# A change to a kernel

A Trainium2 kernel in raw Bass. Each change is traced through the code before it is run; then its result is given, and at the end why.

## The inputs

From the reference program:

~~~python
D_MODEL = 1024
BATCH = 1
SEQ = 512
DEPTH = 2
CHUNK = 64
N_MIXERS = 2
EPS = 1e-6
MLA_HEADS = 8
QK_NOPE = 128
QK_ROPE = 64
V_HEAD = 128
Q_LORA = 384
KV_LORA = 256
ROPE_THETA = 10000.0
Q_BLOCK = 128
SSM_WIDTH = D_MODEL
SSM_GROUP = 16
SSM_GROUPS = SSM_WIDTH // SSM_GROUP
SSM_STATE = 64
DT_MIN = 1e-3
DT_MAX = 1e-1
D_FF = 2816
CONV_W = 3
N_MLA_LAYERS = (DEPTH + 1) // 2
N_SSM_LAYERS = DEPTH // 2
kernel_name = "hybrid_mla_s5_convffn_stream_encoder"
~~~

The reference program's inputs, by name, type and shape:

~~~text
x: float32 [1, 512, 1024]
positions: int32 [1, 512]
mla_w_a: float32 [1, 1024, 704]
mla_g_q: float32 [1, 384]
mla_g_kv: float32 [1, 256]
mla_w_uq: float32 [1, 384, 1536]
mla_w_ukv: float32 [1, 256, 2048]
mla_w_o: float32 [1, 1024, 1024]
ssm_w_in: float32 [1, 1024, 1024]
ssm_lambda_re: float32 [1, 64, 64]
ssm_lambda_im: float32 [1, 64, 64]
ssm_log_dt: float32 [1, 64]
ssm_b_re: float32 [1, 64, 64, 16]
ssm_b_im: float32 [1, 64, 64, 16]
ssm_c_re: float32 [1, 64, 16, 64]
ssm_c_im: float32 [1, 64, 16, 64]
ssm_d: float32 [1, 1024]
ssm_w_glu: float32 [1, 1024, 2048]
ffn_w_up: float32 [2, 1024, 5632]
ffn_conv_w: float32 [2, 3, 5632]
ffn_conv_b: float32 [2, 5632]
ffn_w_down: float32 [2, 2816, 1024]
g_mix: float32 [2, 1024]
g_ffn: float32 [2, 1024]
g_final: float32 [1024]
~~~

## The kernel

This version passes the check below. Parts that the changes do not touch are left out, as marked.

~~~python
from contextlib import ExitStack
import numpy as np
import concourse.bass as bass
from concourse import mybir
P = 128
D, S, DEPTH = 1024, 512, 2
KD = D // P
TT = S // P
EPS = 1e-6
CHUNK = 64
HEADS, NOPE, ROPE, VH = 8, 128, 64, 128
Q_LORA, KV_LORA = 384, 256
# ... lines 13 to 20 left out
LQ = S // 64
NK = S // LQ
NJ = KD
# ... lines 24 to 26 left out
RH = 3
# ... lines 28 to 38 left out
FR = mybir.dt.float32r
# ... lines 40 to 48 left out
FIRST = {}
# ... lines 50 to 52 left out
    FIRST[_n] = _b
    _b += _c
    PHASE_OF += [_n] * _c
NBLOCKS = _b
# ... lines 57 to 76 left out
UNIT_END.update({FIRST["uq"] + _c: 2 * HEADS + 2 * _c + 2 for _c in range(6)})
def _bank(b):
    n = PHASE_OF[b]
    i = b - FIRST[n]
    if n == "wa":
        return (0, 1, 6, 7, 4, 5)[i]
# ... lines 83 to 89 stand in the diff
        return (4, 7)[i]
    if b < FIRST["win"]:
        return (0, 1, 7)[(b - FIRST["wo"] - 2) % 3]
    return (7, 0, 1)[(b - FIRST["up10"]) % 3]
BANK = [_bank(b) for b in range(NBLOCKS)]
def bank_free(b):
    return max([WA_READ.get(c, nth(c)) for c in range(b) if BANK[c] == BANK[b]], default=0)
TILE0, SQ0 = {}, {}
_b = 0
for _n, _c in [("x", 8), ("c", 5), ("o", 8), ("n_wo", 8), ("h00", 8), ("h01", 8), ("h02", 6), ("n_dn02", 8),
               ("y", 8), ("n_glu", 8), ("h10", 8), ("h11", 8), ("h12", 6)]:
    TILE0[_n] = _b
    _b += _c
_b = 0
for _n, _c in [("x", 8), ("c", 5), ("n_wo", 8), ("n_dn02", 8), ("n_glu", 8), ("n_dn12", 8)]:
    SQ0[_n] = _b
    _b += _c
NORMS = ["x", "kv", "q", "n_wo", "n_dn02", "n_glu", "n_dn12"]
SQ_END = {"x": 8, "kv": 8 + KKV, "q": 13, "n_wo": 21, "n_dn02": 29, "n_glu": 37, "n_dn12": 45}
WIDTH = {"q": Q_LORA, "kv": KV_LORA}
FFN0 = range(FIRST["wo"], FIRST["win"])
# ... lines 111 to 115 left out
for _b in FFN0:
# ... lines 117 to 121 left out
    for _o in OPS_AT[_b]:
        if _o % MAT_OPS == MAT_OPS // 2 - 1:
            SPILL_AT[_b + 5] = ("O", _o // MAT_OPS)
        if _o % MAT_OPS == MAT_OPS - 1:
            _n = max(_b + 3, FIRST["up00"])
            while _n - FIRST[PHASE_OF[_n]] < 2:
                _n += 1
            MAT_AT[_n] = _o // MAT_OPS
# ... lines 130 to 136 stand in the diff
assert len(TURN_AT) == 2 * len(TURN_PIECES) and all(any(_o % 3 == 0 for _o in OPS_AT[_b]) for _b in TURN_AT)
def build(nc, d):
    ctx = ExitStack()
    with ctx:
        base = [(nc.sbuf_base + 63) // 64 * 64]
# ... lines 142 to 149 left out
        def sem(name):
            return ctx.enter_context(nc.semaphore(name))
        X = keep("X", [P, KD, S])
        g_at = base[0]
        GH = keep("GH", [P, KD, S], FR)
        GL = keep("GL", [P, KD, S], FR)
        ah_at = base[0]
        AH = keep("AH", [P, KD, S], FR)
        al_at = base[0]
        AL = keep("AL", [P, KD, S], FR)
        RAW = [keep(f"RAW{i}", [P, 8 * P]) for i in range(RW)]
        WH = [keep(f"WH{i}", [P, 8 * P], FR) for i in range(RH)]
        WL = [keep(f"WL{i}", [P, 8 * P], FR) for i in range(RH)]
# ... lines 163 to 171 left out
        STD = keep("STD", [P, TT])
# ... lines 173 to 205 left out
        FB, _ = place("FB", [P, S], F32, q_at + 2048 * 5)
        SSKV, _ = place("SSKV", [P, S], F32, q_at + 2048 * 4)
# ... lines 208 to 217 left out
        WARM, _ = place("WARM", [P, S], F32, at)
# ... lines 219 to 246 left out
        BRE, _ = place("BRE", [P, NQ, C], F32, gm_at)
        BIM, _ = place("BIM", [P, NQ, C], F32, gm_at + 2048)
        KP, at = place("KP", [P, C, 2 * LQ - 1], F32, at)
        KT, at = place("KT", [P, LQ, C * LQ], F32, at)
        U2, XR, XI, UB, Y2, YB, RT = ([None, None] for _ in range(7))
        U2 = [None] * 3
        TM, O2 = [None] * NJ, [None] * NJ
# ... lines 254 to 274 left out
        VAL, _ = place("VAL", [P, S], F32, A0)
        SIG, _ = place("SIG", [P, S], F32, A0 + 2048)
        bank = [ctx.enter_context(nc.psum_tensor(f"bank{i}", [P, S], F32)) for i in range(8)]
        OD = nc.dram_tensor("od_scratch", (NJ, P, 2, QJ * C * LQ), F32, kind="Internal").ap()
        KD_ = nc.dram_tensor("kd_scratch", (NJ, P, LQ, C * LQ), F32, kind="Internal").ap()
        UD = nc.dram_tensor("ud_scratch", (NJ, P, LQ, NK), F32, kind="Internal").ap()
        TD = nc.dram_tensor("td_scratch", (3, P, P), F32, kind="Internal").ap()
        YD = nc.dram_tensor("yd_scratch", (NJ, P, LQ, NK), F32, kind="Internal").ap()
        s_raw = [sem(f"raw{i}_loaded") for i in range(RW)]
        s_hi, s_lo, s_mm, s_ev = sem("w_hi"), sem("w_lo"), sem("block_done"), sem("bank_read")
        s_rawh, s_hih, s_loh = [sem("raw0_half"), sem("raw1_half")], sem("w_hi_half"), sem("w_lo_half")
        s_thi, s_act = sem("tile_hi"), sem("tile_lo")
        s_sq, s_ss = sem("squared"), sem("sq_summed")
        s_st, s_std, s_dg, s_bc, s_rstd = sem("stat"), sem("std"), sem("diag"), sem("bcast"), sem("rstd")
        s_x = [sem(f"x{k}_loaded") for k in range(KD)]
        s_par, s_tab, s_pos, s_const = sem("gain_loaded"), sem("tables_loaded"), sem("pos_loaded"), sem("const_made")
        s_sml, s_ang, s_trig = sem("lambda_loaded"), sem("angles"), sem("trig")
        s_ra, s_cs, s_tdw, s_tdr = sem("rotary_angles"), sem("rotary_trig"), sem("trig_written"), sem("trig_spread")
        s_tv, s_fb, s_un, s_uh = sem("latent_squares"), sem("factor_copied"), sem("unit_done"), sem("unit_hi")
        s_read = {"kq": sem("kq_read"), "v": sem("v_read"), "r": sem("rope_read")}
        s_rq, s_rh, s_qr = sem("rope_turned"), sem("rope_hi"), sem("rope_halves")
        s_den, s_b, s_bb, s_neg = sem("ssm_den"), sem("B_loaded"), sem("B_made"), sem("C_negated")
        s_swp = [sem("even_halves_swapped"), sem("odd_halves_swapped")]
        s_sc, s_mx, s_p, s_pn, s_pt, s_ptc, s_pv = (sem(n) for n in (
            "scores", "row_max", "exps", "probs", "probs_t", "probs_t_copied", "pv"))
        s_c, s_cv, s_sg, s_h = (sem(n) for n in ("tap2", "conv", "gate", "hidden"))
        s_spar, s_pw, s_wk, s_wcs = sem("s5_loaded"), sem("powers"), sem("turn_powers"), sem("turns")
        s_O, s_G, s_bbk, s_et, s_etc = sem("O"), sem("G"), sem("BBK"), sem("ET"), sem("ET_copied")
        s_kp, s_k0, s_kt, s_kw, s_ow = sem("KP"), sem("K0"), sem("KT"), sem("kd_written"), sem("od_written")
        s_tmr, s_or = [sem(f"TM{j}_loaded") for j in range(NJ)], [sem(f"O{j}_loaded") for j in range(NJ)]
        s_uw, s_ur = sem("ud_written"), [sem(f"U{i}_loaded") for i in range(3)]
        s_rt, s_E, s_X, s_Y, s_g = sem("RT"), sem("E"), sem("states"), sem("Y"), sem("gelu")
        s_yw, s_yr = sem("yd_written"), [sem("YB0_loaded"), sem("YB1_loaded")]
        s_sig = sem("sigmoid")
        s_fin, s_out = sem("final"), sem("out_written")
        s_lh, s_xh, s_sqh, s_ssh, s_mh, s_sdh, s_rch, s_bch, s_xg = (sem(n) for n in (
# ... lines 311 to 322 stand in the diff
                for j in LAST3 for h in range(2)}
        HALF_W = (slice(0, 4 * P), slice(4 * P, 8 * P))
        block = ctx.enter_context(nc.Block())
        def gain(kind, k):
            g0 = {"mix0": 0, "mix1": KD, "ffn0": 2 * KD, "ffn1": 3 * KD, "final": 4 * KD,
                  "q": 5 * KD, "kv": 5 * KD + KQ}[kind]
            return GAIN[:, g0 + k:g0 + k + 1]
        def span(name):
            return range(FIRST[name], FIRST[name] + BLOCKS[name])
        def cmaj(dram):
            return bass.AP(dram.tensor, dram.offset, [[NK, P], [C * LQ * NK, GJ], [1, NK]])
        @block.sync
        def _(sp):
            def load(b):
                if b >= NBLOCKS:
                    return
                name = PHASE_OF[b]
                if b >= RW:
                    sp.wait_ge(s_lo, b - RW + 1)
                n = UNITS[name] * P
                sp.dma_start(RAW[b % RW][:, :n], d["w_" + name][b - FIRST[name]]).then_inc(s_raw[b % RW], 16)
            def load_half(b, h):
                sp.dma_start(RAW[b][:, HALF_W[h]], d["w_wa"][b][:, HALF_W[h]]).then_inc((s_rawh if h == 0 else s_raw)[b], 16)
            def x_in(k):
                sp.dma_start(X[:, k, :], d["x"][k]).then_inc(s_x[k], 16)
# ... lines 348 to 385 left out
            def swap(k):
                if k == 0:
                    sp.wait_ge(s_ev, WA_READ[5])
# ... lines 389 to 397 left out
            for b in range(4, FIRST["win"] + 4):
                load(b)
# ... lines 400 to 413 left out
            def u_out(j):
                sp.wait_ge(s_ev, nth(FIRST["win"] + j))
                sp.dma_start(UD[j], UB[j % 2][:]).then_inc(s_uw, 16)
            def u_in(j):
                if j >= 3:
# ... lines 419 to 427 stand in the diff
                sp.wait_ge(s_yw, 16 * (j + 1))
                sp.dma_start(YB[j % 2][:], YD[j]).then_inc(s_yr[j % 2], 16)
            def lags_in(j):
                k = KD_[j]
                sp.wait_ge(s_kw, 16 * (j + 1))
                if j in PLACE_FREE:
                    sp.wait_ge(s_Y, PLACE_FREE[j])
                sp.dma_start(TM[j][:], bass.AP(k.tensor, k.offset, [[C * LQ, P], [C * LQ * P, GJ], [1, C * LQ]])
                             ).then_inc(s_tmr[j], 16)
            sp.wait_ge(s_act, TILE0["h02"] + THIRDS[2][1])
            for j in (0, 1, 6):
                lags_in(j)
# ... lines 440 to 462 stand in the diff
                    sp.wait_ge(s_fin, len(PARTS) * h + i + 1)
                    sp.dma_start(d["out"][k:e, :, HALF[h]].rearrange("k p s -> p k s"), X[:, k:e, HALF[h]]
                                 ).then_inc(s_out, 16)
            sp.wait_ge(s_out, 16 * 2 * len(PARTS))
        @block.scalar
        def _(act):
            act_ = nc.scalar.activation
            def hi(b):
                if b >= NBLOCKS:
# ... lines 472 to 478 stand in the diff
                elif b >= RH:
                    act.wait_ge(s_mm, nth(b - RH))
                act_(w_hi(b)[:, :n], RAW[b % RW][:, :n], ACT.Copy).then_inc(s_hi, 1)
            def std(norm):
                act.wait_ge(s_st, NORMS.index(norm) + 1)
                if norm in ("kv", "q"):
                    act.wait_ge(s_tv, NORMS.index(norm))
                act_(STD[:], MSQ[:] if norm in ("kv", "q") else bank[2][:, 0:TT], ACT.Sqrt, bias=EPST[:, 0:1],
                     scale=1.0 / WIDTH.get(norm, D)).then_inc(s_std, 1)
# ... lines 488 to 490 left out
            def x_hi(k):
                act.wait_ge(s_x[k], 16)
                act_(GH[:, k, :], X[:, k, :], ACT.Identity, scale=gain("mix0", k)).then_inc(s_thi, 1)
            def x_square(k):
                if k >= 2:
                    act.wait_ge(s_ss, k - 1)
                square(X[:, k, :], SQ[k % 2], "x", k)
            def latent_square(b, j, used):
                act.wait_ge(s_mm, nth(b))
                act.wait_ge(s_ss, used)
                square(bank[BANK[b]][:], SQ[j], "c", b)
            def latent_hi(b, j):
                act.wait_ge(s_ev, WA_READ[b])
                act_(AH[:, b, :], CT[j][:], ACT.Copy).then_inc(s_thi, 1)
            def factor(norm, dst):
                act.wait_ge(s_bc, NORMS.index(norm) + 1)
                act_(dst[:], bank[3][:], ACT.Copy).then_inc(s_fb, 1)
            def hi_half(b, h):
                act.wait_ge((s_rawh if h == 0 else s_raw)[b], 16)
                act_(WH[b][:, HALF_W[h]], RAW[b][:, HALF_W[h]], ACT.Copy).then_inc(s_hih if h == 0 else s_hi, 1)
# ... lines 511 to 553 left out
            act_(NSIN[:], TRIG[1][:], ACT.Copy, scale=-1.0).then_inc(s_cs, 1)
# ... lines 555 to 557 left out
            def unit_hi(u):
# ... lines 559 to 561 left out
                if kind == "k":
                    act_(KH[:, i, :], src, ACT.Copy).then_inc(s_uh, 1)
                elif kind == "n":
                    act_(QH[:, i, :], src, ACT.Copy).then_inc(s_uh, 1)
                elif kind == "v":
                    b, t = i // TT, i % TT
                    act_(V[:, t, 512 * b:512 * b + 512], src, ACT.Copy).then_inc(s_read["v"], 1)
                else:
                    if i >= 2:
                        act.wait_ge(s_qr, i - 1)
                    act_(RAWR[(i + 1) % 3][:], src, ACT.Copy).then_inc(s_read["r"], 1)
            def key_rope_hi():
                act.wait_ge(s_rq, 1)
                act_(KR1[:], RAWR[0][:], ACT.Copy).then_inc(s_rh, 1)
            def rope_hi(r, parts=(0, 1)):
# ... lines 577 to 580 left out
                if 1 in parts:
                    act_(QRS[64:128, 2 * r + 1, :], t[64:128, :], ACT.Copy).then_inc(s_rh, 1)
# ... lines 583 to 666 left out
            def next_tile(key, kind, j, b):
                act.wait_ge(s_ev, nth(b))
                if kind != "final":
                    act_(GH[:, j, :], X[:, j, :], ACT.Identity, scale=gain(kind, j)).then_inc(s_thi, 1)
                square(X[:, j, :], SQ[j % 2], key, j)
                if kind == "final":
                    act_(X[:, j, :], X[:, j, :], ACT.Identity, scale=gain(kind, j)).then_inc(s_xg, 1)
            for j, b in enumerate(span("wo")):
                act.wait_ge(s_mm, nth(b))
# ... lines 676 to 679 left out
            def block_rows(j):
                if j >= 1:
                    act.wait_ge(s_et, j)
                for r, t in enumerate((BBR, BBI)):
                    for gi in range(2):
                        rows = slice(64 * gi, 64 * gi + 64)
                        m = act_(BBK[rows, r, :, C * gi:C * gi + C], t[rows, QJ * j:QJ * j + QJ, :], ACT.Copy)
                m.then_inc(s_bbk, 1)
            def matrices_out(j):
# ... lines 689 to 693 left out
                act_(KP[:, :, LQ:], bank[6][:, 0:P].rearrange("p (c s) -> p c s", s=LQ)[:, :, 0:LQ - 1],
                     ACT.Copy).then_inc(s_etc, 1)
            def lags_out(j):
# ... lines 697 to 702 left out
                act_(KT[:].rearrange("p t (c s) -> p t c s", s=LQ), lags, ACT.Copy).then_inc(s_kt, 1)
# ... lines 704 to 710 left out
            def ffn(l, done):
# ... lines 712 to 716 left out
                for t, (f0_, n) in enumerate(THIRDS):
# ... lines 718 to 721 left out
                    def hid(i):
                        act.wait_ge(s_h, h0 + i + 1)
                        act_(AH[:, i, :], HH[:], ACT.Copy).then_inc(s_thi, 1)
                    for i in range(n):
                        for p in range(2):
                            b = FIRST[f"up{l}{t}"] + 2 * i + p
                            c = 2 * h0 + 2 * i + p
                            act.wait_ge(s_mm, nth(b))
# ... lines 730 to 732 left out
                            act.wait_ge(s_ev, nth(b))
# ... lines 734 to 742 left out
                    for j, b in enumerate(span(f"dn{l}{t}")):
# ... lines 744 to 746 left out
                        act.wait_ge(s_mm, nth(b))
# ... lines 748 to 754 left out
            def final_squares(h):
                for i, j in enumerate(LAST3):
# ... lines 757 to 761 left out
                    act_(SQ[j % 2][:, HALF[h]], X[:, j, HALF[h]], ACT.Square).then_inc(s_sqh, 1)
                    if j < KD - 1:
                        act_(X[:, j, HALF[h]], X[:, j, HALF[h]], ACT.Identity, scale=gain("final", j)).then_inc(s_xg, 1)
            def final_std(h):
                act.wait_ge(s_mh, h + 1)
                act_(STD[:, 2 * h:2 * h + 2], bank[2 + 2 * h][:, 0:2], ACT.Sqrt, bias=EPST[:, 0:1],
                     scale=1.0 / D).then_inc(s_sdh, 1)
            ffn(0, ("n_wo", "n_dn02", "mix1"))
            std("n_dn02")
            def decay(j):
                if j >= 2:
                    act.wait_ge(s_X, j - 1)
                else:
                    act.wait_ge(s_k0, NJ + 1 + 1)
                act_(RT[j % 2][:, :, 1:], small["r8"][:, QJ * j:QJ * j + QJ].unsqueeze(2).broadcast_to(
                    [P, QJ, NK - 1]), ACT.Copy).then_inc(s_rt, 1)
            def gelu(j):
                act.wait_ge(s_Y, j + 1)
                if j >= 2:
                    act.wait_ge(s_yw, 16 * (j - 1))
                for gi in range(2):
# ... lines 783 to 811 stand in the diff
                act_(SIG[:], bank[BANK[b]][:], ACT.Sigmoid).then_inc(s_sig, 1)
                next_tile("n_glu", "ffn1", i, b)
            ffn(1, ("n_glu", "n_dn12", "final"))
            act_(STD[:], STD[:], ACT.Sqrt)
            for h in range(2):
# ... lines 817 to 820 left out
            nc.scalar.dma_start(d["out"][k:e, :, HALF[1]].rearrange("k p s -> p k s"), X[:, k:e, HALF[1]]).then_inc(s_out, 16)
        @block.vector
        def _(dve):
            v = nc.vector
            def lo(b):
                if b >= NBLOCKS:
                    return
                n = UNITS[PHASE_OF[b]] * P
                dve.wait_ge(s_hi, b + 1)
                v.tensor_tensor(w_lo(b)[:, :n], RAW[b % RW][:, :n], w_hi(b)[:, :n].bitcast(F32),
                                ALU.subtract).then_inc(s_lo, 1)
            def add_square(key, j, ss=None, first=False):
# ... lines 833 to 837 left out
                else:
                    dve.wait_ge(s_ss, n)
                    v.tensor_tensor(ss[:], ss[:], SQ[j % 2][:], ALU.add).then_inc(s_ss, 1)
            def rstd_cols(norm, col):
                dve.wait_ge(s_std, NORMS.index(norm) + 1)
# ... lines 843 to 851 left out
            def rstd_copy(norm, dst):
                dve.wait_ge(s_bc, NORMS.index(norm) + 1)
                v.tensor_copy(dst[:], bank[3][:]).then_inc(s_rstd, 1)
                v.drain()
            def rstd(norm, dst, col):
                dve.wait_ge(s_std, NORMS.index(norm) + 1)
                v.reciprocal(col[:], STD[:]).then_inc(s_dg, 1)
# ... lines 859 to 878 left out
            def x_lo(k):
                dve.wait_ge(s_thi, k + 1)
                v.scalar_tensor_tensor(out=GL[:, k, :], in0=X[:, k, :], scalar=gain("mix0", k),
                                       in1=GH[:, k, :].bitcast(F32), op0=ALU.mult, op1=ALU.subtract).then_inc(s_act, 1)
            def lo_half(b, h):
                dve.wait_ge(s_hih if h == 0 else s_hi, b + 1)
                v.tensor_tensor(WL[b][:, HALF_W[h]], RAW[b][:, HALF_W[h]], WH[b][:, HALF_W[h]].bitcast(F32),
                                ALU.subtract).then_inc(s_loh if h == 0 else s_lo, 1)
# ... lines 887 to 903 left out
            def latent(b, j, factor):
                g = gain("kv", b) if b < KKV else gain("q", b - KKV)
                dve.wait_ge(s_fb, factor)
                if b >= KKV:
                    dve.wait_ge(s_act, TILE0["c"] + b - 1)
                v.scalar_tensor_tensor(out=CT[j][:], in0=bank[BANK[b]][:], scalar=g, in1=FB[:],
                                       op0=ALU.mult, op1=ALU.mult).then_inc(s_ev, 1)
            def latent_lo(b, j):
                dve.wait_ge(s_thi, TILE0["c"] + b + 1)
                v.tensor_tensor(AL[:, b, :], CT[j][:], AH[:, b, :].bitcast(F32), ALU.subtract).then_inc(s_act, 1)
            def mean_square(norm):
                c0 = TT * NORMS.index(norm)
                dve.wait_ge(s_st, NORMS.index(norm) + 1)
# ... lines 917 to 920 left out
            v.tensor_tensor(SSKV[:], SQ[0][:], SQ[1][:], ALU.add).then_inc(s_ss, 2)
# ... lines 922 to 950 left out
            def unit_lo(u):
                kind, i = unit_kind(u)
                hi_, lo_ = (KH, KL) if kind == "k" else (QH, QL)
# ... lines 954 to 971 left out
            def rope_lo(r, parts=(0, 1)):
                t = RAWR[(r + 1) % 3]
                dve.wait_ge(s_rh, r + 2)
                for i in parts:
                    rows, other = (slice(0, 64), slice(64, 128)) if i == 0 else (slice(64, 128), slice(0, 64))
# ... lines 977 to 1143 left out
            def turn_op(i):
                c, o = divmod(i, 2)
                n, q0, nq = TURN_PIECES[c]
                sl, ks = slice(q0, q0 + nq), slice(1, n)
# ... lines 1148 to 1174 left out
            for j, b in enumerate(span("wo")):
                dve.wait_ge(s_mm, nth(b))
# ... lines 1177 to 1182 left out
            def ffn(l, done):
                rstd(done[0], RSTD, RCOL)
                for t, (f0_, n) in enumerate(THIRDS):
# ... lines 1186 to 1190 left out
                    def hidden_lo(i):
                        dve.wait_ge(s_thi, hk + i + 1)
                        v.tensor_tensor(AL[:, i, :], HH[:], AH[:, i, :].bitcast(F32), ALU.subtract).then_inc(s_act, 1)
                    for i in range(n):
                        for p in range(2):
                            b = FIRST[f"up{l}{t}"] + 2 * i + p
                            c = 2 * h0 + 2 * i + p
                            dve.wait_ge(s_mm, nth(b))
                            v.tensor_tensor(Z[p][:, 2:S + 2], bank[BANK[b]][:], RSTD[:], ALU.mult).then_inc(s_ev, 1)
# ... lines 1200 to 1221 left out
                    for j, b in enumerate(span(f"dn{l}{t}")):
# ... lines 1223 to 1225 left out
                        dve.wait_ge(s_mm, nth(b))
# ... lines 1227 to 1234 left out
            def final_add(j, h):
                dve.wait_ge(s_lh, 3 * h + j - (KD - 3) + 1)
                v.tensor_tensor(X[:, j, HALF[h]], bank[LAST[j, h]][:, HALF[h]], X[:, j, HALF[h]], ALU.add).then_inc(s_xh, 1)
            def final_sum(j, h):
# ... lines 1239 to 1242 left out
                v.tensor_tensor(SS[:, HALF[h]], SS[:, HALF[h]], SQ[j % 2][:, HALF[h]], ALU.add).then_inc(s_ssh, 1)
            def final_factor(h):
                dve.wait_ge(s_sdh, h + 1)
                v.reciprocal(RCOL[:, 2 * h:2 * h + 2], STD[:, 2 * h:2 * h + 2]).then_inc(s_rch, 1)
# ... lines 1247 to 1265 left out
            def u_out(j):
                b = FIRST["win"] + j
                dve.wait_ge(s_mm, nth(b))
                if j >= 2:
                    dve.wait_ge(s_uw, 16 * (j - 1))
                v.tensor_tensor(UB[j % 2][:], bank[BANK[b]][:].rearrange("p (k s) -> p s k", s=LQ),
                                RSTD[:].rearrange("p (k s) -> p s k", s=LQ), ALU.mult).then_inc(s_ev, 1)
            def states(j):
                p = j % 2
                n = QJ * NK
                sh = [P, 2, n]
                wc, ws = (t[:, QJ * j:QJ * j + QJ, :].rearrange("p q k -> p (q k)").unsqueeze(1).broadcast_to(sh)
                          for t in (WC, WS))
                rt = RT[p][:].rearrange("p q k -> p (q k)")
                e = bank[2 + p][:].rearrange("p (r n) -> p r n", r=2)
                q = "p (q k) -> p q k"
                if j == 0:
                    dve.wait_ge(s_wcs, 1)
                dve.wait_ge(s_E, j + 1)
                v.drain()
                v.tensor_tensor(SA[:], e, wc, ALU.mult)
                v.tensor_tensor(SB[:], e, ws, ALU.mult)
                v.drain()
                v.tensor_tensor(SE[:, 0], SA[:, 0], SB[:, 1], ALU.add)
                v.tensor_tensor(SE[:, 1], SA[:, 1], SB[:, 0], ALU.subtract)
                v.drain()
                dve.wait_ge(s_rt, j + 1)
                for r in range(2):
                    v.tensor_tensor_scan(SA[:, r], rt, SE[:, r], 0.0, ALU.mult, ALU.add)
                v.drain()
                v.tensor_tensor(SE[:], SA[:], wc, ALU.mult)
                v.tensor_tensor(SB[:], SA[:], ws, ALU.mult)
                v.drain()
                if j >= 2:
                    dve.wait_ge(s_Y, j - 1)
                v.tensor_tensor(XR[p][:, :, 1:], SE[:, 0].rearrange(q, k=NK), SB[:, 1].rearrange(q, k=NK), ALU.subtract)
                v.tensor_tensor(XI[p][:, :, 1:], SB[:, 0].rearrange(q, k=NK), SE[:, 1].rearrange(q, k=NK),
# ... lines 1303 to 1339 stand in the diff
            v.drain()
            ffn(1, ("n_glu", "n_dn12", "final"))
            final_add(KD - 3, 0)
            final_sum(KD - 3, 0)
            final_add(KD - 2, 0)
# ... lines 1345 to 1359 left out
        def _(pool):
# ... lines 1361 to 1403 left out
            tt(f["t3"], f["t1"], f["t2"], ALU.add).then_inc(s_ang, 1)
# ... lines 1405 to 1437 left out
            for k in range(LQ):
# ... lines 1439 to 1448 left out
            while 2 * n < NK:
# ... lines 1450 to 1453 left out
            def fetch(j):
                g.dma_start(O2[j][:], OD[j].rearrange("p r (q n) -> p r q n", q=QJ)).then_inc(s_or[j], 16)
            pool.wait_ge(s_ow, 16 * NJ)
            pool.wait_ge(s_et, NJ)
            pool.wait_ge(s_act, TILE0["h02"] + THIRDS[2][1])
            for j in (0, 1, 6):
# ... lines 1460 to 1466 stand in the diff
                fetch(j)
        @block.tensor
        def _(pe):
            mm = nc.tensor.matmul
            def unit(b, u, hi_, lo_, k, start, stop, out=None):
                out = bank[BANK[b]][:] if out is None else out
                wh, wl = w_hi(b)[:, u * P:(u + 1) * P], w_lo(b)[:, u * P:(u + 1) * P]
                mm(out, wh, hi_[:, k, :], start=start, stop=False)
                mm(out, wh, lo_[:, k, :], start=False, stop=False)
                return mm(out, wl, hi_[:, k, :], start=False, stop=stop)
            def ready(b):
                pe.wait_ge(s_lo, b + 1)
                if bank_free(b) > 0:
                    pe.wait_ge(s_ev, bank_free(b))
            def stats(norm, ss=None):
                ss = ss or SS
                c0 = {"kv": TT, "q": 2 * TT}.get(norm, 0)
                pe.wait_ge(s_ss, SQ_END[norm])
                for t in range(TT):
                    for r0 in range(0, P, 32):
                        m = mm(bank[2][r0:r0 + 32, c0 + t:c0 + t + 1], ss[:, t * P + r0:t * P + r0 + 32], ONES[:, 0:1],
                               start=True, stop=True)
                m.then_inc(s_st, 1)
            def spread_column(out, t):
                return mm(out[:, t * P:(t + 1) * P], RCOL[:, t:t + 1].broadcast_to([P, P]), IDENT[:], start=True, stop=True)
            def bcast(norm):
                pe.wait_ge(s_dg, NORMS.index(norm) + 1)
                if norm.startswith("n_"):
                    for t in range(TT):
                        m = spread_column(bank[3], t)
# ... lines 1497 to 1503 stand in the diff
                    pe.wait_ge(s_act, tile0 + HEADS - 1)
                for k in range(n - 1):
                    if name != "wo":
                        pe.wait_ge(s_act, tile0 + k + 1)
                    unit(B, k, hi_, lo_, k, k == 0, False)
                def second(k):
                    if k == 0:
                        ready(B + 1)
                    return unit(B + 1, k, hi_, lo_, k, k == 0, k == n - 1)
                for k in range(ahead):
                    second(k)
                pe.wait_ge(s_act, tile0 + n)
                unit(B, n - 1, hi_, lo_, n - 1, False, True).then_inc(s_mm, 1)
                if norm:
# ... lines 1518 to 1524 stand in the diff
                    ready(B + 2)
# ... lines 1526 to 1531 stand in the diff
                ready(b)
                for k in range(n):
                    m = unit(b, k, hi_, lo_, k, k == 0, k == n - 1)
                m.then_inc(s_mm, 1)
            pe.wait_ge(s_const, 1)
            for _ in range(4):
                mm(bank[3][:], ONES[:], WARM[:], start=True, stop=True)
            def some(b, ks):
                if 0 in ks and b < 2:
                    pe.wait_ge(s_loh, b + 1)
                elif 0 in ks or (4 in ks and b < 2):
                    ready(b)
                for k in ks:
                    if b == 0:
                        pe.wait_ge(s_act, TILE0["x"] + k + 1)
                    m = unit(b, k, GH, GL, k, k == 0, k == KD - 1)
                if KD - 1 in ks:
                    m.then_inc(s_mm, 1)
# ... lines 1550 to 1569 left out
            def unit_free(u):
# ... lines 1571 to 1574 left out
                elif UNIT_BANK[u] == 4:
                    pe.wait_ge(s_ev, WA_READ[4])
                else:
                    pe.wait_ge(s_ev, WA_READ[{0: 0, 1: 1, 5: 5}[UNIT_BANK[u]]])
            def project(u):
# ... lines 1580 to 1582 left out
                if kind == "k":
                    b = FIRST["ukv"] + 2 * (i // 4)
                    pe.wait_ge(s_lo, b + 1)
                    if u == 0:
                        pe.wait_ge(s_act, TILE0["c"] + KKV)
# ... lines 1588 to 1598 left out
                else:
# ... lines 1600 to 1602 left out
                    if c == 0:
                        pe.wait_ge(s_act, TILE0["c"] + KKV + KQ)
# ... lines 1605 to 1618 left out
            def scores(n):
# ... lines 1620 to 1636 left out
                mm(out, QRS[:, h, qs], KR2[h % 2][:, :N], start=False, stop=True).then_inc(s_sc, 1)
# ... lines 1638 to 1648 left out
            def pv(h, kbs):
                if 0 in kbs:
# ... lines 1651 to 1656 left out
                    if h >= 2:
                        pe.wait_ge(s_act, TILE0["o"] + h - 1)
# ... lines 1659 to 1663 left out
            pe.wait_ge(s_ev, 6)
# ... lines 1665 to 1673 left out
            def heads(i, ks):
                for h in ks:
                    pe.wait_ge(s_act, TILE0["o"] + h + 1)
                    m = unit(WO + i, h, AH, AL, h, h == 0, h == KD - 1)
                if KD - 1 in ks:
                    m.then_inc(s_mm, 1)
# ... lines 1680 to 1746 left out
            def final_sums(h):
# ... lines 1748 to 1750 left out
                for t, rows, cols in tiles:
                    mm(bank[2 + 2 * h][rows, t:t + 1], SS[:, cols], ONES[:, 0:1], start=(t == 0), stop=False,
                       skip_group_check=True)
                pe.wait_ge(s_sqh, 3 * h + 3)
                for t, rows, cols in tiles:
                    m = mm(bank[2 + 2 * h][rows, t:t + 1], SQ[1][:, cols], ONES[:, 0:1], start=False, stop=True,
                           skip_group_check=True)
# ... lines 1758 to 1763 left out
            ffn(0, "n_wo", TILE0["n_wo"])
            def inputs(j):
                pe.wait_ge(s_ur[j % 3], 16 * (j // 3 + 1))
                if j == 0:
                    pe.wait_ge(s_etc, NJ)
                if j >= 2:
                    pe.wait_ge(s_X, j - 1)
                for q in range(QJ):
                    for r in range(2):
                        for gi in range(2):
                            rows = slice(64 * gi, 64 * gi + 64)
                            c0 = (QJ * r + q) * NK
                            m = mm(bank[2 + j % 2][rows, c0:c0 + NK], ET[:, j, r, q, rows], U2[j % 3][:, 2 * q + gi, :],
                                   start=True, stop=True)
                m.then_inc(s_E, 1)
            def outputs_of_inputs(j):
                p = j % 2
                pe.wait_ge(s_tmr[j], 16)
                if j == 1:
                    pe.wait_ge(s_ev, nth(FIRST["win"] + 2))
                if j >= 2:
# ... lines 1785 to 1840 stand in the diff
                last_half(j, 0, range(6))
            last_half(KD - 3, 1, range(4))
            final_sums(0)
            last_half(KD - 3, 1, range(4, 6))
            last_half(KD - 2, 1, range(2))
            final_spread(0)
# ... lines 1847 to 1850 left out
def kernel(**inp):
# ... lines 1852 to 1857 left out
    def blocks(w, n=P):
# ... lines 1859 to 1886 left out
    glu = a["ssm_w_glu"][0].reshape(D, 2, KD, P).transpose(0, 2, 1, 3).reshape(D, 2 * D)
# ... lines 1888 to 1910 left out
~~~

## The check

Each version is built for the chip and then run in the instruction-level simulator with its race detector on. The run must end, and the outputs must be finite and agree with the reference within bounds. A version can fail by a data race, a semaphore race, a deadlock, NaN or inf, wrong values, a read of memory that it has not written, or a refusal by the build. The simulator fills memory that was never written with NaN and refuses most reads of bytes that still belong to an earlier tile.

## Change 1, to the kernel above

~~~diff
--- before.py
+++ after.py
@@ -83,7 +83,7 @@
     if n == "win":
         return 7 if i == 2 else (0, 1)[(i + (i > 2)) % 2]
     if n == "glu":
-        return (1, 0, 2)[i % 3]
+        return (1, 0, 2, 4, 5, 6)[i % 6]
     if n in ("uq", "ukv"):
         return None
     if n == "wo" and i < 2:
@@ -130,7 +130,7 @@
             SPILL_AT[_n + 6] = ("K", _o // MAT_OPS)
 SWAP_AT = {FIRST["uq"] + 1: 0, FIRST["uq"] + 4: 1, FIRST["uq"] + 5: 2, FIRST["wo"]: 3, FIRST["wo"] + 1: 4}
 PLACE_FREE = {3: 1, 5: 2, 7: 4}
-LAGS_AT = {2: 4, 3: 3, 4: 5, 6: 7}
+LAGS_AT = {3: 3, 4: 5, 6: 7}
 assert _i == MAT_OPS * NJ and len(MAT_AT) == NJ and len(SPILL_AT) == 2 * NJ
 TURN_PIECES = [(2, 0, NQ), (4, 0, NQ), (8, 0, NQ), (16, 0, NQ), (32, 0, NQ // 2), (32, NQ // 2, NQ // 2)]
 TURN_AT = {_b: _n for _n, _b in enumerate([FIRST[_p] + _c for _p in ("dn00", "dn01") for _c in range(1, 7)])}
@@ -311,12 +311,16 @@
             "last_block_half", "last_x_half", "last_square_half", "sums_half", "stat_half", "final_std_half", "factor_half",
             "factor_spread_half", "x_weighted"))
         HALF = (slice(0, S // 2), slice(S // 2, S))
-        SPARE = FIRST["glu"] + 3
-        SPARE_H, SPARE_L = (t[:, KD - 2:KD, :].rearrange("p a s -> p (a s)") for t in (GH, GL))
+        SPARE = {FIRST["glu"] + 3: KD - 2, FIRST["glu"] + 4: KD - 4}
         def w_hi(b):
-            return SPARE_H if b == SPARE else WH[b % RH][:]
+            if b in SPARE:
+                return GH[:, SPARE[b]:SPARE[b] + 2, :].rearrange("p a s -> p (a s)")
+            return WH[b % RH][:]
         def w_lo(b):
-            return SPARE_L if b == SPARE else WL[b % RH][:]
+            if b in SPARE:
+                return GL[:, SPARE[b]:SPARE[b] + 2, :].rearrange("p a s -> p (a s)")
+            return WL[b % RH][:]
+        COLUMN_TILES = (slice(0, 64), slice(64, 128))
         PARTS = ((0, 3), (3, 5), (5, 7), (7, 8))
         LAST3 = range(KD - 3, KD)
         LAST = {(j, h): (BANK[NBLOCKS - KD + j] if h == 0 else 6 if j == KD - 3 else BANK[NBLOCKS - KD + j - 1])
@@ -419,9 +423,6 @@
                     sp.wait_ge(s_Y, j - 2)
                 sp.wait_ge(s_uw, 16 * (j + 1))
                 sp.dma_start(U2[j % 3][:], cmaj(UD[j])).then_inc(s_ur[j % 3], 16)
-            def y_out(j):
-                sp.wait_ge(s_g, j + 1)
-                sp.dma_start(cmaj(YD[j]), Y2[j % 2][:]).then_inc(s_yw, 16)
             def y_in(j):
                 if j >= 2:
                     sp.wait_ge(s_act, TILE0["y"] + j - 1)
@@ -440,23 +441,20 @@
             load(FIRST["win"] + 4)
             sp.wait_ge(s_mm, nth(FIRST["win"] - 1))
             lags_in(2)
+            lags_in(4)
             for t in range(NJ):
-                u_out(t)
                 if t >= 4:
                     y_in(t - 4)
+                u_out(t)
                 u_in(t)
-                if t >= 3:
-                    y_out(t - 3)
                 load(FIRST["win"] + 5 + t)
                 if t in LAGS_AT:
                     lags_in(LAGS_AT[t])
-            y_in(NJ - 4)
-            y_out(NJ - 3)
-            y_in(NJ - 3)
-            for j in (NJ - 2, NJ - 1):
-                y_out(j)
+            for j in range(NJ - 4, NJ - 1):
                 y_in(j)
-            for b in range(FIRST["win"] + 5 + NJ, NBLOCKS):
+            load(FIRST["win"] + 5 + NJ)
+            y_in(NJ - 1)
+            for b in range(FIRST["win"] + 6 + NJ, NBLOCKS):
                 load(b)
             for h in range(2):
                 for i, (k, e) in enumerate(PARTS[:-1] if h == 1 else PARTS):
@@ -472,7 +470,7 @@
                     return
                 n = UNITS[PHASE_OF[b]] * P
                 act.wait_ge(s_raw[b % RW], 16 * (b // RW + 1))
-                if b == SPARE:
+                if b in SPARE:
                     act.wait_ge(s_mm, nth(FIRST["win"] + NJ - 1))
                 elif b >= RH and PHASE_OF[b - RH] in ("ukv", "uq"):
                     act.wait_ge(s_un, UNIT_END[b - RH])
@@ -783,29 +781,35 @@
                     m = act_(Y2[j % 2][:, gi::2, :], bank[4 + 2 * (j % 2) + gi][:, 0:QJ * NK].rearrange(
                         "p (a k) -> p a k", k=NK), ACT.Gelu_apprx_tanh)
                 m.then_inc(s_g, 1)
+            def y_out(j):
+                act.wait_ge(s_g, j + 1)
+                nc.scalar.dma_start(cmaj(YD[j]), Y2[j % 2][:]).then_inc(s_yw, 16)
             def y_tile(j):
                 act.wait_ge(s_yr[j % 2], 16 * (j // 2 + 1))
-                act_(AH[:, j, :].rearrange("p (k s) -> p s k", s=LQ), YB[j % 2][:], ACT.Copy).then_inc(s_thi, 1)
+                act_(AH[:, j, :], YB[j % 2][:].rearrange("p s k -> p (s k)"), ACT.Copy).then_inc(s_thi, 1)
             decay(0)
             decay(1)
-            for t in range(NJ + 4):
+            for t in range(NJ + 3):
+                if t >= 3:
+                    gelu(t - 3)
+                    y_out(t - 3)
+                if t == NJ + 2:
+                    act_(STD[:], STD[:], ACT.Sigmoid)
                 if t < NJ:
                     act.wait_ge(s_mm, nth(FIRST["win"] + t))
                     hi(FIRST["win"] + t + RH)
-                if 3 <= t < NJ + 3:
-                    gelu(t - 3)
-                if 3 <= t < NJ + 1:
-                    decay(t - 1)
-                if t == NJ + 3:
-                    hi(SPARE)
                 if t >= 4:
                     y_tile(t - 4)
-            act_(STD[:], STD[:], ACT.Sigmoid)
+                if NJ <= t < NJ + len(SPARE):
+                    hi(FIRST["win"] + t + RH)
+                if 2 <= t < NJ:
+                    decay(t)
+            y_tile(NJ - 1)
             for i in range(KD):
                 b = FIRST["glu"] + 2 * i + 1
                 for p in range(2):
                     act.wait_ge(s_mm, nth(b - 1 + p))
-                    if b - 1 + p + RH != SPARE:
+                    if b - 1 + p + RH not in SPARE:
                         hi(b - 1 + p + RH)
                 if i > 0:
                     act.wait_ge(s_ev, nth(b - 2))
@@ -1303,37 +1307,39 @@
                                 ALU.add).then_inc(s_X, 1)
             def y_lo(j):
                 dve.wait_ge(s_thi, TILE0["y"] + j + 1)
-                t = "p (k s) -> p s k"
-                v.tensor_tensor(AL[:, j, :].rearrange(t, s=LQ), YB[j % 2][:],
-                                AH[:, j, :].bitcast(F32).rearrange(t, s=LQ), ALU.subtract).then_inc(s_act, 1)
-            for t in range(NJ + 4):
-                if t < NJ:
-                    u_out(t)
-                if t == 2:
-                    states(0)
-                if t < NJ:
-                    lo(FIRST["win"] + t + RH)
-                if 3 <= t < NJ + 2:
+                v.tensor_tensor(AL[:, j, :], YB[j % 2][:].rearrange("p s k -> p (s k)"),
+                                AH[:, j, :].bitcast(F32), ALU.subtract).then_inc(s_act, 1)
+            for t in range(NJ):
+                if t >= 2:
                     states(t - 2)
-                if t == NJ + 1:
-                    y_lo(t - 5)
-                if t == NJ + 3:
-                    lo(SPARE)
-                if t >= 4 and t != NJ:
+                u_out(t)
+                lo(FIRST["win"] + t + RH)
+                if 4 <= t < NJ - 1:
                     y_lo(t - 4)
+            states(NJ - 2)
+            y_lo(NJ - 5)
+            states(NJ - 1)
+            y_lo(NJ - 4)
+            lo(FIRST["glu"] + 3)
+            y_lo(NJ - 3)
+            lo(FIRST["glu"] + 4)
+            y_lo(NJ - 2)
+            y_lo(NJ - 1)
             for i in range(KD):
                 b = FIRST["glu"] + 2 * i
                 dve.wait_ge(s_mm, nth(b))
                 v.tensor_copy(VAL[:], bank[BANK[b]][:]).then_inc(s_ev, 1)
-                if b + RH != SPARE:
+                if b + RH not in SPARE:
                     lo(b + RH)
                 dve.wait_ge(s_mm, nth(b + 1))
                 dve.wait_ge(s_sig, i + 1)
                 v.drain()
                 v.tensor_tensor(VAL[:], VAL[:], SIG[:], ALU.mult)
                 v.drain()
-                v.tensor_tensor(X[:, i, :], VAL[:], X[:, i, :], ALU.add).then_inc(s_ev, 1)
-                lo(b + 1 + RH)
+                x = X[:, i, :].rearrange("p (k s) -> p s k", s=LQ)
+                v.tensor_tensor(x, VAL[:].rearrange("p (s k) -> p s k", s=LQ), x, ALU.add).then_inc(s_ev, 1)
+                if b + 1 + RH not in SPARE:
+                    lo(b + 1 + RH)
                 next_tile("n_glu", "ffn1", i, first=(i == 0))
             for p in range(2):
                 v.memset(Z[p][:, 0:2], 0.0)
@@ -1460,7 +1466,6 @@
                 fetch(j)
             pool.wait_ge(s_mm, nth(FIRST["win"] - 1))
             fetch(2)
-            pool.wait_ge(s_ur[2], 16)
             fetch(4)
             for j in (3, 5, 7):
                 pool.wait_ge(s_Y, PLACE_FREE[j])
@@ -1497,7 +1502,7 @@
                     m.then_inc(s_bc, 1)
                     return
                 mm(bank[3][:], ONES[:], DIAG[:].rearrange("p a b -> p (a b)"), start=True, stop=True).then_inc(s_bc, 1)
-            def first_pair(name, tile0, n, hi_, lo_, norm=None, ahead=0):
+            def first_pair(name, tile0, n, hi_, lo_, norm=None, ahead=0, inside=None):
                 B = FIRST[name]
                 ready(B)
                 if name == "wo":
@@ -1518,7 +1523,7 @@
                     stats(norm)
                 for k in range(ahead, n):
                     m = second(k)
-                    if name == "win" and k == ahead + 2:
+                    if name == "win" and k == ahead:
                         bcast(norm)
                 m.then_inc(s_mm, 1)
                 if norm:
@@ -1526,6 +1531,8 @@
                     for k in range(n):
                         if name != "win" and k == 2:
                             bcast(norm)
+                        if inside and k == 6:
+                            inside()
                         m = unit(B + 2, k, hi_, lo_, k, k == 0, k == n - 1)
                     m.then_inc(s_mm, 1)
             def whole(b, n, hi_, lo_):
@@ -1785,56 +1792,63 @@
                     pe.wait_ge(s_g, j - 1)
                 for gi in range(2):
                     for q in range(QJ):
-                        mm(bank[4 + 2 * p + gi][:, q * NK:(q + 1) * NK], TM[j][:, 2 * q + gi, :], U2[j % 3][:, 2 * q + gi, :],
-                           start=(q == 0), stop=False, skip_group_check=True)
+                        for rows in COLUMN_TILES:
+                            mm(bank[4 + 2 * p + gi][rows, q * NK:(q + 1) * NK], TM[j][:, 2 * q + gi, rows],
+                               U2[j % 3][:, 2 * q + gi, :], start=(q == 0), stop=False, skip_group_check=True)
             def outputs_of_states(j):
                 p = j % 2
                 pe.wait_ge(s_X, j + 1)
                 pe.wait_ge(s_or[j], 16)
                 for r, x in enumerate((XR, XI)):
                     for q in range(QJ):
-                        for gi in range(2):
-                            rows = slice(64 * gi, 64 * gi + 64)
-                            m = mm(bank[4 + 2 * p + gi][:, q * NK:(q + 1) * NK], O2[j][rows, r, q, :], x[p][rows, q, 0:NK],
-                                   start=False, stop=(r == 1), skip_group_check=True)
+                        for out in COLUMN_TILES:
+                            for gi in range(2):
+                                rows = slice(64 * gi, 64 * gi + 64)
+                                m = mm(bank[4 + 2 * p + gi][out, q * NK:(q + 1) * NK], O2[j][rows, r, q, out],
+                                       x[p][rows, q, 0:NK], start=False, stop=(r == 1), skip_group_check=True)
                 m.then_inc(s_Y, 1)
             def outputs(j):
                 outputs_of_inputs(j)
                 outputs_of_states(j)
             def glu_part(blocks, ks):
-                for i in blocks:
-                    b = FIRST["glu"] + i
-                    for k in ks:
+                for k in ks:
+                    for i in blocks:
+                        b = FIRST["glu"] + i
                         if k == 0:
                             ready(b)
                             if BANK[b] == 2:
                                 pe.wait_ge(s_X, NJ - 1)
+                            if BANK[b] == 4:
+                                pe.wait_ge(s_g, NJ - 1)
                         pe.wait_ge(s_act, TILE0["y"] + k + 1)
                         m = unit(b, k, AH, AL, k, k == 0, k == KD - 1)
-                    if KD - 1 in ks:
-                        m.then_inc(s_mm, 1)
-            first_pair("win", TILE0["n_dn02"], KD, GH, GL, norm="n_dn02", ahead=3)
-            for t in range(2, NJ):
-                if t > 2:
-                    whole(FIRST["win"] + t, KD, GH, GL)
-                inputs(t - 2)
-                if t >= 3:
-                    outputs(t - 3)
+                        if k == KD - 1:
+                            m.then_inc(s_mm, 1)
+            first_pair("win", TILE0["n_dn02"], KD, GH, GL, norm="n_dn02", ahead=3, inside=lambda: inputs(0))
+            for t in range(3, NJ):
+                b = FIRST["win"] + t
+                ready(b)
+                for k in range(KD):
+                    if k == 4:
+                        inputs(t - 2)
+                        outputs(t - 3)
+                    m = unit(b, k, GH, GL, k, k == 0, k == KD - 1)
+                m.then_inc(s_mm, 1)
+            glu_part((0,), range(3))
             inputs(NJ - 2)
-            glu_part((0,), (0, 1))
             outputs(NJ - 3)
+            glu_part((1,), range(3))
             inputs(NJ - 1)
-            glu_part((0,), (2,))
-            glu_part((1,), (0,))
             outputs(NJ - 2)
-            outputs_of_inputs(NJ - 1)
-            glu_part((1,), (1, 2))
-            outputs_of_states(NJ - 1)
-            glu_part((0, 1), (3,))
-            glu_part((2,), range(4))
-            for k in range(4, KD):
-                glu_part((0, 1, 2), (k,))
-            for b in span("glu")[3:]:
+            glu_part((2,), range(3))
+            glu_part((0, 1, 2), (3,))
+            outputs(NJ - 1)
+            glu_part((0, 1, 2), (4,))
+            glu_part((3,), range(5))
+            for k in range(5, KD):
+                glu_part(range(4), (k,))
+            pe.wait_ge(s_g, NJ)
+            for b in span("glu")[4:]:
                 whole(b, KD, AH, AL)
             ffn(1, "n_glu", TILE0["n_glu"])
             for j in LAST3:
~~~

### Trace

**1. Hunks in order.**
- `_bank`: `glu` rotates over banks 1, 0, 2, 4, 5, 6.
- `LAGS_AT`: loses `2: 4`.
- `SPARE`: a dict, glu+3 in G tiles 6-7 and glu+4 in tiles 4-5.
- SP: `y_out` removed, `lags_in(4)` early, `y_in(t-4)` before `u_out(t)`.
- ACT: `y_out` issued here with `s_yw`; loop reordered; `y_tile` writes AH in (s k) order.
- DVE: `y_lo` in (s k) order, loop reordered, X add through a permuted view.
- Pool: `wait_ge(s_ur[2], 16)` gone.
- PE: `bcast` earlier, `inside` hook, column tiles of 64, `inputs`/`outputs` inside win blocks, `glu_part` k-outer.

**2. Glu banks.** Are the new banks free? With `(0, 1)[(i + (i > 2)) % 2]`, win+6 is in bank 1 and win+7 in bank 0. glu+0 (bank 1) and glu+1 (bank 0) wait for them through `bank_free`. glu+2 (bank 2) waits `s_X >= 7`, so states(6), the last reader of bank 2, is done. glu+3 (bank 4) waits `s_g >= 7`: gelu(6) was the last even gelu on banks 4 and 5. glu+4 (bank 5) and glu+5 (bank 6) come after `pe.wait_ge(s_g, NJ)`. Repeats (glu+6 in bank 1, glu+9 in bank 4) wait on `s_ev`. Closed by those waits.

**3. Spare weights.** ACT's t=0..7 gives hi(win+3)..hi(glu+2); t=8 gives glu+3 and t=9 glu+4; the glu loop skips both and resumes at glu+5, glu+6. DVE's order is the same, so `s_hi` and `s_lo` still count blocks. The writes to GH tiles 4-7 wait `s_mm` of win+7, the last win block. `next_tile` overwrites GH tile 4 only at i=4, after `s_ev` of glu+9, and PE finishes glu+4 before glu+9. glu+5 waits for glu+2, its ring predecessor. Sound.

**4. Permuted time axis.** YB is [P, LQ=8, NK=64]; flattened, column s*64+k holds time 8k+s. AH and AL agree. VAL and SIG carry that order, and `x = X[:, i, :].rearrange("p (k s) -> p s k", s=LQ)` receives VAL split as `(s k)`. The shapes are [P, 8, 64] on both sides and the element matches. The values hold.

**5. Column tiles.** Rows 0:64 and 64:128 each get `start=(q == 0)`. The Trainium skill's PSUM page says that `first_mm` clears the bank in the quadrants written: 0-1, then 2-3. At q=1 the bits of those columns are clear, so the product overwrites, and the states' matmuls then add. Row tile `gi` always writes bank 4+2p+gi, so the two 64-row tiles never meet in a bank. Legal and correctly summed.

**6. Deadlock, first trips.** inputs(0) inside win+2 needs U2[0]: DVE u_out(0) needs block win and RSTD, and `bcast` is already issued at k==ahead in win+1. DVE t=2 runs states(0) before u_out(2); E(0) is issued before win+2 ends, so it advances. win+3 at k=4: inputs(1) needs SP t=1, outputs(0) needs states(0). ACT t=3: gelu(0), y_out(0), then `s_mm` of win+3, which comes after outputs(0).

**7. Deadlock, middle and last trips.** win+6: inputs(4) needs SP t=4, which first runs y_in(0), needing only y_out(0) from ACT t=3. outputs(3) needs states(3) at DVE t=5, after y_lo(0), fed by ACT t=4. At t=7, y_in(3) needs y_out(3) (ACT t=6) and y_lo(1) (DVE t=5); then u_in(7) needs s_Y >= 5, given in win+7. decay(7) needs s_X >= 6, states(5) at DVE t=7. At the tail, glu k=3 needs y_lo(3), after states(6), whose inputs(6) precedes it on PE. k=4 needs y_lo(4), after states(7), fed by inputs(7), already issued. y_in(6) needs y_lo(4); y_in(7) needs y_out(7) at ACT t=10, after gelu(7) and outputs(7), which need no later y. No cycle is found.

**8. TM[4] and O2[4] early.** Both now move after `s_mm` of win-1, as TM[2] and O2[2] do. Does anything live until U2[2] occupy those bytes? The placement (lines 254 to 274) is left out, so this stays open.

**9. `y_out` on ACT and `s_yw`.** All eight DMAs add 16 to the single `s_yw`. Before, SP issued y_out(t-3) after y_in(t-4) had waited `s_yw >= 16 * (t - 3)`, so write j was issued only after write j-1 had landed. Does anything keep that now?
- ACT between y_out(0) (t=3) and y_out(1) (t=4) does: wait s_mm win+3, hi(win+6), decay(3) (s_X >= 2), gelu(1) (s_Y >= 2; its `s_yw` wait starts only at j=2), s_g >= 2. None of these follows from y_out(0) landing.
- The PE side: outputs(1) needs U2[1], s_X >= 2, the O2/TM loads and s_ev of win+2. SP's y_in(0) sits at t=4, after u_in(2) and u_in(3), so it gates nothing of outputs(1).
- So y_out(0) and y_out(1) may be in flight together, while SP waits `s_yw >= 16` for y_in(0).

**10. Same question, middle and last.** Before y_out(4) at ACT t=7, y_tile(2) at t=6 required y_in(2), hence `s_yw >= 16 * 3`; gelu(4) asks `s_yw >= 16 * 3` again. y_out(3) is unconstrained. For y_out(7) the latest count asked is `s_yw >= 16 * 6`. At least one earlier write is always possibly outstanding, and SP waits `s_yw >= 16 * (j + 1)` meanwhile.

**11. Does the shared queue repair it?** The DMA page says that a copy's up to 16 engines finish independently, that completion is not FIFO per issuing engine, and that with two DMAs in flight on one semaphore a wait for 16*(k+1) can pass on the later one's early increments. So y_in(0) could read YD[0] before it has fully landed, and gelu(j)'s `s_yw >= 16 * (j - 1)` could release Y2 too soon. The printed loads seen in flight together use separate semaphores: `s_tmr[j]`, `s_or[j]`, `s_x[k]`. `s_uw` is shared, but u_in(j) waits on it before u_out(j+1).

**12. Remainder.** y_in(j) waits y_lo(j-2), so YB and `s_yr` parities hold. The removal of `y_out` from SP takes only its `s_g` wait, which ACT repeats.

**13. Weighing.** Banks, weight ring, permutation and ordering close. The one fault found is `s_yw`, whose waits can be met by increments of a different `y_out`. It is present on the dependency graph for every j, even if ordinary timing lets each write land first. The forecast is that the race detector reports this semaphore; the doubt is whether it treats successive DMAs of one queue as ordered, and step 8 is a lesser risk.

Verdict before the run: it fails with a semaphore race (chance of passing: 35 in 100).

### Result

The version failed with a semaphore race.

~~~text
SemaphoreRace: Activation (I-1883) increments semaphore 204:yd_written from 16 to 32 and is not ordered after SP (I-531)'s wait for it >= 16, which can be met by Activation (I-1872) (incremented it to 16) and also by this update: on hardware the wait may pass after either.
~~~

## Trying a fix

Step 9 found this fault. The two Activation updates of `yd_written` are `y_out(0)`, reaching 16, and `y_out(1)`, going from 16 to 32; SP's wait for 16 is `y_in(0)`. Write j must be issued only once write j-1 has landed, which a wait in `y_out` supplies for every j.

~~~diff
--- before.py
+++ after.py
@@ -784,4 +784,6 @@
             def y_out(j):
                 act.wait_ge(s_g, j + 1)
+                if j >= 1:
+                    act.wait_ge(s_yw, 16 * j)
                 nc.scalar.dma_start(cmaj(YD[j]), Y2[j % 2][:]).then_inc(s_yw, 16)
             def y_tile(j):
~~~

Each write's increment now follows the full arrival of all earlier ones, so the waits in `y_in` and `gelu` can be met only by the increments they count. The added wait depends on a write already issued on the same engine, so it closes no cycle and leaves every count alone. The main risk is a second fault that the first hid, chiefly the early `TM[4]` and `O2[4]` loads, whose placement is left out. Chance of passing: 82 in 100.

The patched version passed the check.

The run confirms that making each `y_out` wait for the previous write removes the race; the patched version was not run on a chip. The patch cures the fault and gives up any overlap between successive writes. "Write j must be issued only once write j-1 has landed" holds only while all the writes share `s_yw`. With one semaphore for each parity of j, as `s_yr` has, and with the waits of `gelu` and `y_in` moved to it, write j would need only write j-2 landed, which the wait in `gelu(j)` already asks.

## Why change 1 failed

The rule behind the message is this: an increment that a wait did not count is safe when ordered after the wait or after the increments it counted. In the passing kernel SP's own queue ran `y_in(t - 4)`, with its wait, before `y_out(t - 3)`. The Trainium skill's DMA page agrees on the hazard. A chip could thus read stale YD rows; not run.

The trace in hindsight. The trace reached the real cause. Step 9 decided it; step 11 gave the chip's mechanism.

Step 9's list for outputs(1) holds: `pe.wait_ge(s_g, j - 1)` belongs to the `if j >= 2` branch, so it adds no wait at j=1. Step 10 holds as well: at t=6 y_tile(2) requires only `s_yw >= 16 * 3`, leaving y_out(3) unconstrained before y_out(4).

Step 12 is wrong to say that removing `y_out` from SP "takes only its `s_g` wait": it also takes the program order of each `y_in` wait before the next `y_out`, which is the order that step 9 found missing. Step 13's "for every j" goes one too far for `y_in`: the wait of `y_in(7)` counts all eight writes, so no later write can meet it.

Step 8 rested on left-out placement lines. The patched version leaves the early `lags_in(4)` and `fetch(4)` in place and passes, which settles that doubt for the simulator. The doubt in step 13, whether DMAs of one queue count as ordered, is settled by the message for the increments of these two writes.

To carry over. When a DMA moves to another engine's queue, find what used to order each wait on its completion semaphore before the next increment; if only the old queue's program order did, two transfers can now be in flight on one semaphore, and a wait that counts only the first can pass on increments of the second.
